# A change to a kernel

A Trainium2 kernel in raw Bass. Each change is traced through the code before it is run; then its result is given, and at the end why.

## The inputs

From the reference program:

~~~python
D_MODEL = 1024
BATCH = 1
SEQ = 256
DEPTH = 2
CONF_WIDTH = 512
CONF_KERNEL = 31
SSM_D_INNER = 1024
SSM_HEADDIM = 64
SSM_HEADS = SSM_D_INNER // SSM_HEADDIM
SSM_GROUPS = 2
SSM_STATE = 128
SSM_CONV = 4
SSM_CHUNK = 128
SSM_XBC = SSM_D_INNER + 2 * SSM_GROUPS * SSM_STATE
ATTN_HEADS = 8
ATTN_HEAD_DIM = 64
ATTN_WIDTH = ATTN_HEADS * ATTN_HEAD_DIM
MOBA_BLOCK = 256
MOBA_TOPK = 3
MOBA_Q_CHUNK = 64
FFN_DENSE = 2816
N_EXPERTS = 8
MOE_TOPK = 2
FFN_EXPERT = 3584
N_BRANCHES = 3
EPS = 1e-6
IN_SPLITS = (2 * CONF_WIDTH, SSM_D_INNER, SSM_XBC, SSM_HEADS, 3 * ATTN_WIDTH, N_BRANCHES * D_MODEL)
IN_WIDTH = 2 * CONF_WIDTH + SSM_D_INNER + SSM_XBC + SSM_HEADS + 3 * ATTN_WIDTH + N_BRANCHES * D_MODEL
kernel_name = 'hybrid_conformer_ssd_moba_moe_block'
~~~

The reference program's inputs, by name, type and shape:

~~~text
x: float32 [1, 256, 1024]
c: float32 [1, 1024]
norm1_w: float32 [2, 1024]
norm2_w: float32 [2, 1024]
ada_w: float32 [2, 1024, 6144]
ada_b: float32 [2, 6144]
w_in: float32 [2, 1024, 8208]
conf_conv_w: float32 [2, 31, 512]
conf_conv_b: float32 [2, 512]
conf_ln_w: float32 [2, 512]
conf_ln_b: float32 [2, 512]
conf_out: float32 [2, 512, 1024]
ssm_conv_w: float32 [2, 4, 1536]
ssm_conv_b: float32 [2, 1536]
ssm_dt_bias: float32 [2, 16]
ssm_A_log: float32 [2, 16]
ssm_D: float32 [2, 16]
ssm_norm_w: float32 [2, 1024]
ssm_out: float32 [2, 1024, 1024]
attn_out: float32 [2, 512, 1024]
mix_out: float32 [2, 1024, 1024]
ffn_w_gate: float32 [1, 1024, 2816]
ffn_w_up: float32 [1, 1024, 2816]
ffn_w_down: float32 [1, 2816, 1024]
moe_router_w: float32 [1, 1024, 8]
moe_router_b: float32 [1, 8]
moe_w_gate: float32 [1, 8, 1024, 3584]
moe_w_up: float32 [1, 8, 1024, 3584]
moe_w_down: float32 [1, 8, 3584, 1024]
final_norm_w: float32 [1024]
~~~

## The kernel

This version passes the check below. Parts that the changes do not touch are left out, as marked.

~~~python
import concourse.bass as bass
from concourse import mybir
from contextlib import ExitStack
P = 128
D_MODEL, SEQ, DEPTH = 1024, 256, 2
KT = D_MODEL // P
TT = SEQ // P
CONF_WIDTH, CONF_TAPS = 512, 31
CT = CONF_WIDTH // P
HEADS_S, GROUPS = 16, 2
DI = 1024
XT = 12
SSM_TAPS = 4
HEADS_A, DH = 8, 64
IN_WIDTH = 8208
DT_COL = 3584
FFN_DENSE, FFN_EXPERT, EXPERTS = 2816, 3584, 8
EPS = 1e-6
NEG = -1e30
PADC = CONF_TAPS - 1
VAL, GLU, Z, XBC, Q, K, V, GATE = 0, 4, 8, 16, 28, 32, 36, 40
W_CHUNKS = 32
LOOPED = 12
ADA_CHUNKS = 24
ADA_FIRST = 8
# ... lines 26 to 33 stand in the diff
R_N1, R_N2, R_ADA, R_CB, R_LW, R_LB, R_SB, R_SN, R_FN = 0, 8, 16, 64, 68, 72, 76, 88, 96
ROWS = 104
def ring_plan():
    order = []
    for l in range(DEPTH):
        order += [("w", l, n) for n in range(W_CHUNKS)]
        order += [("conf", l, a) for a in range(2)] + [("attn", l, a) for a in range(2)]
        order += [("ssm", l, a) for a in range(4)] + [("mix", l, a) for a in range(4)]
        if l == 0:
            for g in range(GD):
                order += [("g", 0, g), ("u", 0, g)] + ([("d", 0, g - 1)] if g else [])
            order += [("d", 0, GD - 1)]
    plan, last, fills, nxt = {}, {}, [0] * SLOTS, 0
    for key in order:
        if key[0] in "gud":
            slot = {"g": 0, "u": 2, "d": 4}[key[0]] + key[2] % 2
        else:
            slot, nxt = nxt % SLOTS, nxt + 1
        fills[slot] += 1
        plan[key] = (slot, fills[slot], last.get(slot))
        last[slot] = key
    return order, plan, last, fills
def expert_units():
    order = []
    for g in range(GE):
        order += [("g", g, 0), ("g", g, 1), ("u", g, 0), ("u", g, 1)]
        if g:
            order += [("d", g - 1, 0), ("d", g - 1, 1)]
    order += [("d", GE - 1, 0), ("d", GE - 1, 1)]
    return order, {key: n for n, key in enumerate(order)}
def trunk(nc, x, c, norm1_w, norm2_w, ada_w, ada_b, w_in, conf_conv_w, conf_conv_b, conf_ln_w, conf_ln_b, conf_out,
# ... lines 65 to 71 left out
    UNIT, AT = expert_units()
    moe_w_gate, moe_w_up, moe_w_down = moe_w_gate[0], moe_w_up[0], moe_w_down[0]
    ctx = ExitStack()
    with ctx:
# ... lines 76 to 122 left out
        ps = ctx.enter_context(nc.psum_tensor("ps", [P, 8, 512], fp32))
# ... lines 124 to 133 left out
        hmx = proj[:, 0:8, :].rearrange("p (b j) n -> p b j n", b=2)
        hmt = proj[:, 0:8, :].rearrange("p (b j) n -> p b (j n)", b=2)
        ysb = proj[:, 8:16, :].rearrange("p (t a) n -> p t (a n)", t=TT)
        xg = proj[:, 16:24, :]
# ... lines 138 to 141 left out
        silx = proj[:, 38:42, :].rearrange("p (b j) n -> p b (j n)", b=2)
        hst = proj[:, 42:46, :].rearrange("p (b j) n -> p b (j n)", b=2)
# ... lines 144 to 166 left out
        unit_s = sem("expert_unit_consumed")
        esil_s = sem("expert_silu")
        ehm_s = sem("expert_h_mid")
        eht_s = sem("expert_h_transposed")
        ehte_s = sem("expert_h_T_ready")
# ... lines 172 to 271 left out
        ye_s = sem("y_evacuated")
# ... lines 273 to 277 left out
        HM0 = 2
        DN0 = 2
        CF0 = 2
        def released(key):
            kind, l, a = key
            if kind == "w":
                return proj_s, W_CHUNKS * l + a + 1
            if kind == "conf":
                return om_s, 16 * l + 2 * a + 2
            if kind == "attn":
                return om_s, 16 * l + 4 + 2 * a + 2
            if kind == "ssm":
                return om_s, 16 * l + 8 + a + 1
            if kind == "mix":
                return om_s, 16 * l + 12 + a + 1
            if kind in "gu":
                return gu_s, 2 * a + 2
            return dn_s, DN0 + a + 1
        def slot_of(key):
            s, n, _ = PLAN[key]
            return s, 16 * n
        def wide(s):
            return ring[:, s, :].rearrange("p (k n) -> p k n", k=8)
        def half(s):
            return ring[:, s, :].rearrange("p (k n) -> p k n", k=4)
        def rows2(s):
            return ring[:, s, :].rearrange("p (j n) -> p j n", j=2)
        def cols4(u):
# ... lines 306 to 311 stand in the diff
                if i == len(SIZES) - 1:
                    body(SIZES[i])
                    return
                with eng.If(count <= SIZES[i]):
                    body(SIZES[i])
                with eng.Else():
                    at(i + 1)
                    eng.nop()
            at(0)
        @block.sync
        def _(sp):
            def columns(w, col, width):
                return w[:, col:col + width].rearrange("(k p) n -> p k n", p=P)
            sp.dma_start(crow, c[0].rearrange("(m p) -> m p", p=P)).then_inc(c_in_s, 16)
            for a in range(ADA_FIRST):
                if a == 2:
                    sp.dma_start(x_in[:, 0, :], x[0, 0:P, :]).then_inc(x_in_s, 16)
                    sp.dma_start(x_in[:, 1, :], x[0, P:2 * P, :]).then_inc(x_in_s, 16)
                if a == ADA_FIRST - 1:
                    sp.wait_ge(aacc_s, 1)
                sp.dma_start(ada_first[a].rearrange("p (k n) -> p k n", k=KT), columns(ada_w[0], 256 * a, 256)
                             ).then_inc(afirst[a], 16)
            for key in ORDER:
                kind, l, a = key
                s, _, before = PLAN[key]
                if before is not None:
                    sp.wait_ge(*released(before))
                if kind == "w":
                    src, dst = columns(w_in[l], 256 * a + (HEADS_S if 256 * a >= DT_COL else 0), 256), wide(s)
                elif kind == "conf":
                    src, dst = columns(conf_out[l], 512 * a, 512), half(s)
                elif kind == "attn":
                    src, dst = columns(attn_out[l], 512 * a, 512), half(s)
                elif kind == "ssm":
                    src, dst = columns(ssm_out[l], 256 * a, 256), wide(s)
                elif kind == "mix":
                    src, dst = columns(mix_out[l], 256 * a, 256), wide(s)
                elif kind == "g":
                    src, dst = columns(ffn_w_gate[0], 256 * a, 256), wide(s)
                elif kind == "u":
                    src, dst = columns(ffn_w_up[0], 256 * a, 256), wide(s)
                else:
                    src, dst = ffn_w_down[0][256 * a:256 * a + 256, :].rearrange("(j p) n -> p j n", p=P), rows2(s)
                sp.dma_start(dst, src).then_inc(full[s], 16)
            def expert_load(e, u):
                kind, g, h = UNIT[u]
                if kind == "d":
# ... lines 359 to 361 left out
                else:
                    w = moe_w_gate if kind == "g" else moe_w_up
                    sp.dma_start(cols4(u), w[ds(e, 1)].rearrange("e (k p) n -> p (e k) n", p=P)[:, 4 * h:4 * h + 4,
# ... lines 365 to 381 left out
            with sp.Fori(0, EXPERTS - 1) as e:
                for u in range(EXP_SLOTS, UNITS):
                    sp.wait_ge(unit_s, e * UNITS + (u - EXP_SLOTS + 1))
                    expert_load(e, u)
                for u in range(EXP_SLOTS):
                    sp.wait_ge(unit_s, e * UNITS + (UNITS + u - EXP_SLOTS + 1))
                    expert_load(e + 1, u)
            for u in range(EXP_SLOTS, UNITS):
                sp.wait_ge(unit_s, (EXPERTS - 1) * UNITS + u - EXP_SLOTS + 1)
                expert_load(EXPERTS - 1, u)
            for q in range(2 * TT):
                sp.wait_ge(o_s, q + 1)
                t, cols = q % 2, slice((q // 2) * 512, (q // 2 + 1) * 512)
                sp.dma_start(out[0, t * P:(t + 1) * P, cols], o_tm[:, t, cols]).then_inc(od_s, 16)
            sp.wait_ge(od_s, 16 * 2 * TT)
        @block.gpsimd
        def _(pool):
# ... lines 399 to 430 left out
            for n in range(ADA_FIRST, DEPTH * ADA_CHUNKS):
# ... lines 432 to 437 left out
                for half_k in (4, 2, 1):
# ... lines 439 to 441 left out
                    dst = w[:, 0:half_k, :] if half_k > 1 else aacc[:, a, :].unsqueeze(1)
                    last = g.tensor_tensor(dst, w[:, 0:half_k, :], w[:, half_k:2 * half_k, :], ALU.add)
# ... lines 444 to 447 left out
        def param_loads(layer):
            def rows(v):
                return v.rearrange("(m p) -> m p", p=P)
            for l in (layer,):
                for src, r in ((norm1_w[l], R_N1), (norm2_w[l], R_N2), (ada_b[l], R_ADA), (conf_conv_b[l], R_CB),
                               (conf_ln_w[l], R_LW), (conf_ln_b[l], R_LB), (ssm_conv_b[l], R_SB),
                               (ssm_norm_w[l], R_SN), (final_norm_w, R_FN)):
                    v = rows(src)
# ... lines 456 to 469 left out
        def _(pe):
            mm = nc.tensor.matmul
# ... lines 472 to 488 left out
            def norm_sums(ni):
                for k in range(KT):
                    if k % 2 == 0:
                        pe.wait_ge(sq_s, KT // 2 * ni + k // 2 + 1)
                    last = mm(ps[:, 2, 0:SEQ], ones[:, :], sq[:, k, :], start=(k == 0), stop=(k == KT - 1))
# ... lines 494 to 506 left out
            def w_chunk(l, n, s, fill):
                pe.wait_ge(full[s], fill)
                for j in range(2):
                    for k in range(KT):
                        last = mm(ps[:, n % 2, j * SEQ:(j + 1) * SEQ], wide(s)[:, k, j * P:(j + 1) * P], hT[:, k, :],
                                  start=(k == 0), stop=(k == KT - 1))
                last.then_inc(proj_s, 1)
            def scores(l, h):
# ... lines 515 to 518 left out
                mm(ps[:, 3 + h % 2, 0:P], q[:, 0:P], k[:, 0:P], start=True, stop=True)
                mm(ps[:, 3 + h % 2, P:P + SEQ], q[:, P:SEQ], k[:, :], start=True, stop=True).then_inc(sc_s, 1)
# ... lines 521 to 526 left out
            def pv(l, h):
# ... lines 528 to 531 left out
                mm(ps[p0:p0 + DH, 7, c0:c0 + SEQ], v_tm[:, 0, h * DH:(h + 1) * DH], pT[:, h % 2, 0:SEQ],
                   start=True, stop=False)
                mm(ps[p0:p0 + DH, 7, c0 + P:c0 + SEQ], v_tm[:, 1, h * DH:(h + 1) * DH], pT[:, h % 2, SEQ:384],
                   start=False, stop=True).then_inc(pv_s, 1)
            def acum_bcast(l, k):
# ... lines 537 to 539 left out
                for r in range(4):
                    h = 4 * hb + r
                    last = mm(ps[:, 3 + k % 2, r * P:(r + 1) * P], dts[:, 4, cc, h:h + 1].broadcast_to([P, P]),
                              triu[:, :], start=True, stop=True)
                last.then_inc(bc_s, 1)
            def y_batch(l, k):
# ... lines 546 to 549 left out
                for r in range(4):
                    h = 4 * hb + r
                    p0, c0 = DH * (h % 2), (r // 2) * SEQ + cc * P
                    dst = ps[p0:p0 + DH, 5 + hb % 2, c0:c0 + P]
                    last = mm(dst, xdt[:, cc, h * DH:(h + 1) * DH], seg[:, k % 2, r, :], start=True, stop=(cc == 0))
                    if cc == 1:
                        last = mm(dst, prev[:, hb // 2, (h % 8) * DH:(h % 8 + 1) * DH], cdec[:, r, :],
                                  start=False, stop=True)
                last.then_inc(y_s, 1)
            def out_pair(l, idx, s, view, kk, cols, rhs):
# ... lines 560 to 562 left out
                for j in range(2):
                    for k in range(kk):
                        last = mm(ps[:, idx % 2, j * SEQ:(j + 1) * SEQ], view(s)[:, k, (cols + j) * P:(cols + j + 1) * P],
                                  rhs[:, k, :], start=(k == 0), stop=(k == kk - 1))
                last.then_inc(om_s, 1)
            def gate_up(g_slot, u_slot, j, x_src, n, first=False):
                for w, c0 in ((g_slot, 0), (u_slot, SEQ)):
                    for k in range(KT):
                        if first and w == g_slot:
                            pe.wait_ge(h_s, KT + k + 1)
                        last = mm(ps[:, j, c0:c0 + n], wide(w)[:, k, j * P:(j + 1) * P], x_src[:, k, 0:n],
                                  start=(k == 0), stop=(k == KT - 1))
                last.then_inc(gu_s, 1)
            def down(slot, b, n, first, stop):
                for j in range(2):
                    for t in range((n + P - 1) // P):
                        rows = min(P, n - t * P)
                        for hf in range(2):
                            dst = ps[0:rows, 2 + 2 * t + hf, :] if rows > HALF else ps[HALF * hf:HALF * hf + rows, 4, :]
                            last = mm(dst, hm[:, b, j, t * P:t * P + rows],
                                      rows2(slot)[:, j, hf * 512:(hf + 1) * 512],
                                      start=(first and j == 0), stop=(stop and j == 1))
                last.then_inc(dn_s, 1)
            for l in range(DEPTH):
# ... lines 587 to 591 left out
                for t in range(TT):
                    for k in range(KT):
                        if t == 0:
                            pe.wait_ge(h_s, 2 * KT * l + k + 1)
                        last = mm(ps[:, 2, 256 + t * HEADS_S:256 + (t + 1) * HEADS_S], hT[:, k, t * P:(t + 1) * P],
# ... lines 597 to 611 left out
                for k in range(CT):
                    last = mm(ps[:, 2, 0:SEQ], ones[:, :], cacc[:, k, :], start=(k == 0), stop=(k == CT - 1))
# ... lines 614 to 629 left out
                for cc in range(TT):
                    mm(ps[:, 2, 336 + cc * HEADS_S:336 + (cc + 1) * HEADS_S], triu[:, :], dts[:, 4, cc, :],
                       start=True, stop=True)
                mm(ps[:, 2, 368:384], ones[:, :], dts[:, 4, 0, :], start=True, stop=True).then_inc(ac_s, 1)
# ... lines 634 to 636 left out
                for k in range(CT):
                    last = mm(ps[:, 2, 0:SEQ], ones[:, :], csq[:, k, :], start=(k == 0), stop=(k == CT - 1))
# ... lines 639 to 644 left out
                for i in range(12):
                    w_next(20 + i)
                    if i == 0:
                        pe.wait_ge(xse_s, 5 * (l + 1))
                        for g in range(GROUPS):
                            for cc in range(TT):
                                last = mm(ps[:, 7, (2 * g + cc) * P:(2 * g + cc + 1) * P],
# ... lines 652 to 672 left out
                    if i == 4:
                        pe.wait_ge(xd_s, l + 1)
                        for g in range(GROUPS):
                            mm(ps[:, 5 + g, :], b_tm[:, g, :], xdtd[:, g * 512:(g + 1) * 512],
# ... lines 677 to 684 left out
                for idx in range(4):
# ... lines 686 to 692 left out
                    if idx == 2:
                        pe.wait_ge(gsq_s, 2 * (l + 1))
                        for g in range(GROUPS):
                            for k in range(4):
                                last = mm(ps[:, 7, g * SEQ:(g + 1) * SEQ], ones[:, :], ysq[:, 4 * g + k, :],
# ... lines 698 to 714 left out
                if l == 0:
# ... lines 716 to 734 left out
                    pe.wait_ge(ye_s, 1)
                    pe.wait_ge(ared_s, ADA_CHUNKS)
                    for m in range(KT):
                        pe.wait_ge(cf_s, m + 1)
                        for t in range(TT):
                            last = nc.tensor.transpose(ps[:, 6 + m % 2, t * P:(t + 1) * P],
                                                       ysb[:, t, m * P:(m + 1) * P], ident[:, :])
                        last.then_inc(c_s, 1)
            for t in range(TT):
                for k in range(KT):
                    if t == 0:
                        pe.wait_ge(h_s, 3 * KT + k + 1)
                    last = mm(ps[:, 0, t * EXPERTS:(t + 1) * EXPERTS], hT[:, k, t * P:(t + 1) * P], rw[:, k, :],
# ... lines 748 to 756 left out
            mm(ps[:, 1, 0:8], striu[:, :], mask[:, 0, :], start=True, stop=True)
            mm(ps[:, 1, 8:16], ones[:, :], mask[:, 0, :], start=True, stop=False)
            mm(ps[:, 1, 8:16], striu[:, :], mask[:, 1, :], start=False, stop=True)
            mm(ps[:, 1, 16:24], ones[:, :], mask[:, 0, :], start=True, stop=False)
            mm(ps[:, 1, 16:24], ones[:, :], mask[:, 1, :], start=False, stop=True).then_inc(cum_s, 1)
            C_BASE, PER = KT, 1 + 2 * KT
            def gather(free_at, n):
                for m in range(KT):
                    pe.wait_ge(cf_s, free_at + m)
                    for t in range(TT):
                        last = mm(ps[:, 6 + (m + 1) % 2, 0:n], h_tm[:, t, m * P:(m + 1) * P], p_m[:, t, 0:n],
                                  start=(t == 0), stop=(t == TT - 1))
                    last.then_inc(c_s, 1)
            pe.wait_ge(htm_s, TT)
            pe.wait_ge(p_s, 1)
            gather(CF0 + C_BASE - 1, SEQ)
            pe.wait_ge(rk_s, 2)
            C1 = C_BASE + KT
            def scatter(n, free_at):
                slot_tiles = (n + P - 1) // P
                for m in range(KT):
                    pe.wait_ge(cf_s, free_at + m)
                    for st in range(slot_tiles):
                        rows = min(P, n - st * P)
                        last = mm(ps[:, 6 + (m + 1) % 2, 0:SEQ], ysb[0:rows, st, m * P:(m + 1) * P],
                                  pgT[0:rows, st, :], start=(st == 0), stop=(st == slot_tiles - 1))
                    last.then_inc(c_s, 1)
            with pe.Fori(0, EXPERTS) as e:
                count = pe.value_load(cnt[0:1, ds(e + 1, 1)], min_val=0, max_val=SEQ)
                before = pe.value_load(cnt[0:1, ds(e, 1)], min_val=0, max_val=SEQ)
                after = pe.value_load(cnt[0:1, ds(e + 2, 1)], min_val=0, max_val=SEQ)
                pe.wait_ge(cf_s, e * PER + CF0 + C1)
                E0, S0, W0, L0 = e * UNITS, e * GE, e * (3 * GE), e * (4 * GE)
                def arrived(key):
                    u = AT[key]
# ... lines 792 to 811 stand in the diff
                        product("g", g, 0)
                    def up(g):
                        if g:
                            pe.wait_ge(ehm_s, S0 + g)
                        product("u", g, 1)
                    def h_transpose(g):
                        pe.wait_ge(ehm_s, S0 + g + 1)
                        for c in range(width // P):
                            last = nc.tensor.transpose(ps[:, 4 + g % 2, c * P:(c + 1) * P],
                                                       hst[:, g % 2, c * P:(c + 1) * P], ident[:, :])
                        last.then_inc(eht_s, 1)
                    def down_rows(g):
# ... lines 824 to 838 stand in the diff
                    for g in range(1, GE):
                        gate(g)
                        h_transpose(g - 1)
                        up(g)
                        if g == 1:
                            scatter_before()
                        down_rows(g - 1)
                    h_transpose(GE - 1)
                    prepare(n)
                    down_rows(GE - 1)
                    pe.sem_inc(wgu_s, 3 * GE)
                def weights_stationary(n):
                    def tile(g, j):
                        if g or j > 1:
                            pe.wait_ge(whm_s, L0 + 4 * g + j - 1)
                        for kind, c0 in (("g", 0), ("u", SEQ)):
                            for h in range(2):
                                w = cols4(arrived((kind, g, h)) if j == 0 else AT[kind, g, h])
                                for k in range(4):
                                    last = mm(ps[:, j % 2, c0:c0 + n], w[:, k, j * P:(j + 1) * P], xg[:, 4 * h + k, 0:n],
                                              start=(h == 0 and k == 0), stop=(h == 1 and k == 3))
                                if j == 3:
                                    last.then_inc(unit_s, 1)
                        if j < 3:
                            last.then_inc(wgu_s, 1)
                    def down_wide(g):
# ... lines 865 to 878 stand in the diff
                        for j in range(4):
                            tile(g, j)
                        if g == 1:
                            scatter_before()
                        if g:
                            down_wide(g - 1)
                    prepare(n)
                    down_wide(GE - 1)
                    pe.sem_inc(eht_s, GE)
                def expert(n):
                    if n <= P:
                        rows_stationary(n)
                    else:
                        weights_stationary(n)
                def scatter_before():
                    pe.wait_ge(ye_s, e + 1)
                    by_size(pe, before, lambda slots: scatter(slots, e * PER + CF0 + C1 - 1))
                def prepare(n):
                    slot_tiles = (n + P - 1) // P
                    pe.wait_ge(pg_s, e + 1)
                    pe.wait_ge(cf_s, e * PER + CF0 + C1 + KT)
                    for st in range(slot_tiles):
                        for t in range(TT):
                            last = nc.tensor.transpose(ps[:, 6, st * SEQ + t * P:st * SEQ + (t + 1) * P],
                                                       pg_m[:, t, st * P:(st + 1) * P], ident[:, :])
                    last.then_inc(c_s, 1)
                    pe.wait_ge(p_s, e + 2)
                    with pe.If(after <= P):
# ... lines 907 to 911 left out
            pe.wait_ge(ye_s, EXPERTS + 1)
# ... lines 913 to 922 left out
        def _(act):
            a_ = nc.scalar.activation
            def norm_squares(ni):
                for i in range(KT // 2):
# ... lines 927 to 930 left out
                    elif ni == 2:
                        act.wait_ge(cf_s, CF0 + 2 * i + 2)
                    else:
                        act.wait_ge(cf_s, CF0 + 2 * KT + (1 + 2 * KT) * EXPERTS + 2 * i + 2)
                    a_(sq[:, 2 * i:2 * i + 2, :], xT[:, 2 * i:2 * i + 2, :], ACT.Square).then_inc(sq_s, 1)
            act.wait_ge(ctr_s, 1)
            a_(ccol[:, :], ps[:, 7, 0:KT], ACT.Silu).then_inc(ccol_s, 1)
            for l in range(DEPTH):
                for dst, src in param_loads(l):
                    act.dma_start(dst, src).then_inc(par_s[l], 16)
                if l == 0:
                    act.wait_ge(xtr_s, 1)
                    for b in range(4):
                        last = a_(xT[:, 2 * b:2 * b + 2, :], ps[:, b, :].rearrange("p (a b) -> p a b", a=2), ACT.Copy)
                    last.then_inc(x_s, 1)
                    norm_squares(0)
            def norm(ni):
                if ni:
                    norm_squares(ni)
                act.wait_ge(var_s, ni + 1)
                a_(rs[:, 1, :], rs[:, 0, :], ACT.Sqrt).then_inc(sd_s, 1)
            def shift(ni, factor, shift_cols):
                for m in range(KT):
                    act.wait_ge(nx_s, KT * ni + m + 1)
                    a_(hT[:, m, :], sq[:, m, :], ACT.Identity, bias=shift_cols[:, m:m + 1],
                       scale=factor[:, m:m + 1]).then_inc(h_s, 1)
            def evac(l, n):
                act.wait_ge(proj_s, W_CHUNKS * l + n + 1)
# ... lines 959 to 974 stand in the diff
                shift(2 * l, acolw[:, 0, :], modc[:, 0:KT])
                act.wait_ge(dtin_s, l + 1)
                a_(dts[:, 1, :, :], dts[:, 1, :, :], ACT.Exp, scale=-1.0).then_inc(dtexp_s, 1)
                a_(alog[:, l, :], alog[:, l, :], ACT.Exp).then_inc(dtexp_s, 1)
                act.wait_ge(dtexp_s, 2 * l + 2)
                a_(dts[:, 2, :, :], dts[:, 1, :, :], ACT.Ln, bias=1.0).then_inc(dtln_s, 1)
                for n in range(4):
                    evac(l, n)
                act.wait_ge(ev_s, 2 + W_CHUNKS * l + 4)
                a_(proj[:, GLU:GLU + CT, :], proj[:, GLU:GLU + CT, :], ACT.Sigmoid).then_inc(sig_s, 1)
                for n in range(4, 17):
                    evac(l, n)
                for q in range(3):
                    act.wait_ge(xv_s, 3 * l + q + 1)
                    a_(xc[:, 4 * q:4 * q + 4, :], xc[:, 4 * q:4 * q + 4, :], ACT.Silu).then_inc(xsil_s, 1)
                evac(l, 17)
                a_(proj[:, Z:Z + 8, :], proj[:, Z:Z + 8, :], ACT.Silu).then_inc(zs_s, 1)
                act.wait_ge(cx_s, l + 1)
                a_(csq[:, :, :], cacc[:, :, :], ACT.Square).then_inc(csq_s, 1)
                evac(l, 18)
                for q in range(4):
                    act.wait_ge(xst_s, 5 * l + q + 1)
                    a_(xs_tm[:, q // 2, (q % 2) * 512:(q % 2 + 1) * 512], ps[:, 3 + q, :],
                       ACT.Copy).then_inc(xse_s, 1)
                act.wait_ge(xst_s, 5 * l + 5)
                a_(b_tm[:, :, :], ps[:, 7, 0:SEQ].rearrange("p (a b) -> p a b", a=2), ACT.Copy).then_inc(xse_s, 1)
                act.wait_ge(acs_s, l + 1)
                a_(dec[:, 1, :], dec[:, 0, :], ACT.Exp).then_inc(dcy_s, 1)
                evac(l, 19)
                act.wait_ge(cvr_s, l + 1)
                a_(rs[:, 1, :], rs[:, 0, :], ACT.Sqrt).then_inc(csd_s, 1)
                act.wait_ge(cn_s, l + 1)
                for m in range(CT):
                    last = a_(cacc[:, m, :], cacc[:, m, :], ACT.Silu, bias=pcol[:, l, R_LB + m:R_LB + m + 1],
                              scale=pcol[:, l, R_LW + m:R_LW + m + 1])
                last.then_inc(cu_s, 1)
                def lmat_exp(k):
                    act.wait_ge(seg_s, 8 * l + k + 1)
                    if k % 2:
                        a_(cdec[:, :, :], ps[:, 3 + k % 2, :].rearrange("p (a b) -> p a b", a=4), ACT.Exp)
                    a_(seg[:, k % 2, :, :], seg[:, k % 2, :, :], ACT.Exp).then_inc(ls_s, 1)
                for i in range(12):
                    if 1 <= i <= 4:
                        for h in (2 * i - 2, 2 * i - 1):
                            b = h % 2
                            act.wait_ge(mx_s, HEADS_A * l + h + 1)
                            a_(sc[:, b, 0:P], sc[:, b, 0:P], ACT.Exp, bias=smx[:, b, 1, 0:1], accum_out=smx[:, b, 2, 0:1])
                            a_(sc[:, b, P:384], sc[:, b, P:384], ACT.Exp, bias=smx[:, b, 1, 1:2],
# ... lines 1023 to 1026 left out
                    if i == 0:
                        for t in range(TT):
                            act.wait_ge(vt_s, 2 * l + t + 1)
                            a_(v_tm[:, t, :], ps[:, 5 + t, :], ACT.Copy).then_inc(vtm_s, 1)
                    if 1 <= i <= 4:
                        for h in (2 * i - 2, 2 * i - 1):
                            act.wait_ge(ptr_s, HEADS_A * l + h + 1)
                            a_(pT[:, h % 2, :], ps[:, 5 + h % 2, 0:384], ACT.Copy).then_inc(pte_s, 1)
                    if i == 4:
                        for g in range(GROUPS):
                            act.wait_ge(stt_s, 2 * l + g + 1)
                            a_(prev[:, g, :], ps[:, 5 + g, :], ACT.Copy).then_inc(prev_s, 1)
                lmat_exp(7)
                act.wait_ge(ev_s, 2 + W_CHUNKS * (l + 1))
                for g in range(3):
                    a_(proj[:, GATE + 8 * g:GATE + 8 * g + 8, :], proj[:, GATE + 8 * g:GATE + 8 * g + 8, :],
                       ACT.Sigmoid).then_inc(gate_s, 1)
                for g in range(GROUPS):
                    act.wait_ge(yz_s, 4 * l + 2 * g + 2)
                    a_(ysq[:, 4 * g:4 * g + 4, :], proj[:, Z + 4 * g:Z + 4 * g + 4, :], ACT.Square).then_inc(gsq_s, 1)
                act.wait_ge(gv_s, l + 1)
                a_(gr[:, 1, :, :], gr[:, 0, :, :], ACT.Sqrt).then_inc(gsd_s, 1)
                norm(2 * l + 1)
                shift(2 * l + 1, acolw[:, 1, :], modc[:, 24:32])
                if l == 0:
                    for T in range(2 * GD):
                        act.wait_ge(gu_s, T + 1)
                        a_(sil[:, T % 2, :], ps[:, T % 2, 0:SEQ], ACT.Silu).then_inc(sil_s, 1)
                    act.wait_ge(dn_s, DN0 + GD)
                    evac_y(SEQ)
            for t in range(TT):
                act.wait_ge(htr_s, t + 1)
                for hf in range(2):
                    last = a_(h_tm[:, t, hf * 512:(hf + 1) * 512], ps[:, 2 + 2 * t + hf, :], ACT.Copy)
                last.then_inc(htm_s, 1)
            act.wait_ge(re_s, 1)
            a_(rt[:, 8, :, 1:2], rt[:, 8, :, 0:1], ACT.Exp).then_inc(rx_s, 1)
            act.wait_ge(rk_s, 2)
            with act.Fori(0, EXPERTS) as e:
                count = act.value_load(cnt[0:1, ds(e + 1, 1)], min_val=0, max_val=SEQ)
                E0, S0, W0, L0 = e * UNITS, e * GE, e * (3 * GE), e * (4 * GE)
                def rows_silu(g, width):
                    act.wait_ge(unit_s, E0 + AT["g", g, 1] + 1)
                    if g >= 2:
                        act.wait_ge(ehm_s, S0 + g - 1)
                    a_(silx[:, g % 2, 0:width], ps[:, 0, 0:width], ACT.Silu).then_inc(esil_s, 1)
                def rows_h_T(g, width):
                    act.wait_ge(eht_s, S0 + g + 1)
                    if g >= 2:
                        act.wait_ge(unit_s, E0 + AT["d", g - 2, 1] + 1)
# ... lines 1077 to 1083 stand in the diff
                            rows_h_T(g - 1, width)
                        rows_h_T(GE - 1, width)
                        act.sem_inc(wsil_s, 4 * GE)
                    else:
                        for g in range(GE):
                            for j in range(4):
                                if j < 3:
                                    act.wait_ge(wgu_s, W0 + 3 * g + j + 1)
                                else:
                                    act.wait_ge(unit_s, E0 + AT["u", g, 1] + 1)
                                if g or j > 1:
                                    act.wait_ge(whm_s, L0 + 4 * g + j - 1)
                                a_(silx[:, j % 2, 0:n], ps[:, j % 2, 0:n], ACT.Silu).then_inc(wsil_s, 1)
                        act.sem_inc(esil_s, GE)
                        act.sem_inc(ehte_s, GE)
                    act.wait_ge(unit_s, E0 + UNITS)
                    evac_y(n)
                by_size(act, count, expert)
            norm(2 * DEPTH)
            for m in range(KT):
                act.wait_ge(nx_s, KT * 2 * DEPTH + m + 1)
                a_(hT[:, m, :], sq[:, m, :], ACT.Copy, scale=pcol[:, 0, R_FN + m:R_FN + m + 1]).then_inc(h_s, 1)
            for q in range(2 * TT):
                act.wait_ge(fin_s, q + 1)
                a_(o_tm[:, q % 2, (q // 2) * 512:(q // 2 + 1) * 512], ps[:, 4 + q, :], ACT.Copy).then_inc(o_s, 1)
        @block.vector
        def _(dve):
            v = nc.vector
            steps = [0]
            def then_wait(ins):
                steps[0] += 1
                ins.then_inc(vst, 1)
                dve.wait_ge(vst, steps[0])
# ... lines 1117 to 1144 left out
            def ada_reduce(l, q, dst):
                dve.wait_ge(atr_s, ADA_CHUNKS // 2 * l + q + 1)
                v.tensor_reduce(dst[:, 4 * q:4 * q + 4],
                                ps[:, ADA_BANK[l] + q % 2, :].rearrange("p (a b) -> p a b", a=4),
                                AX.X, ALU.add).then_inc(ared_s, 1)
            def modulation_bias(l, q0, q1, src):
                dve.wait_ge(ared_s, ADA_CHUNKS // 2 * l + q1)
                c0, c1 = 4 * q0, 4 * q1
                then_wait(v.tensor_tensor(modc[:, c0:c1], src[:, c0:c1], pcol[:, l, R_ADA + c0:R_ADA + c1], ALU.add))
            def factor(l, part):
                s0, w0 = (8, R_N1) if part == 0 else (32, R_N2)
                then_wait(v.scalar_tensor_tensor(acolw[:, part, :], modc[:, s0:s0 + KT], 1.0,
# ... lines 1157 to 1379 left out
            for pick, (m_, mask_) in enumerate(((2, 10), (3, 11))):
# ... lines 1381 to 1398 left out
                last = v.tensor_scalar(p_m[:, t, :], slot_f[:, :], key9[:, t, 0:1], None, ALU.is_equal)
            last.then_inc(p_s, 1)
            v.memset(pgT[:, :, :], 0.0)
            for m in range(KT):
                dve.wait_ge(c_s, KT + m + 1)
                v.tensor_copy(xg[:, m, :], ps[:, 6 + (m + 1) % 2, 0:SEQ]).then_inc(cf_s, 1)
            dve.wait_ge(rx_s, 1)
            then_wait(v.tensor_scalar(rt[:, 8, :, 2:3], rt[:, 8, :, 1:2], 1.0, None, ALU.add))
            then_wait(v.reciprocal(rt[:, 8, :, 3:4], rt[:, 8, :, 2:3]))
            then_wait(v.tensor_tensor(rt[:, 8, :, 4:5], rt[:, 8, :, 1:2], rt[:, 8, :, 3:4], ALU.mult))
            then_wait(v.tensor_tensor(R[13], R[10], rt[:, 8, :, 3:4].broadcast_to([P, TT, EXPERTS]), ALU.mult))
            then_wait(v.tensor_tensor(R[14], R[11], rt[:, 8, :, 4:5].broadcast_to([P, TT, EXPERTS]), ALU.mult))
            then_wait(v.tensor_tensor(gate9[:, :, 0:EXPERTS], R[13], R[14], ALU.add))
            C1, PER = 2 * KT, 1 + 2 * KT
            def merge(products):
                for m in range(KT):
                    dve.wait_ge(c_s, products(m))
                    v.scalar_tensor_tensor(xT[:, m, :], ps[:, 6 + (m + 1) % 2, 0:SEQ], modc[:, 40 + m:41 + m],
                                           xT[:, m, :], ALU.mult, ALU.add).then_inc(cf_s, 1)
            with dve.Fori(0, EXPERTS) as e:
                count = dve.value_load(cnt[0:1, ds(e + 1, 1)], min_val=0, max_val=SEQ)
                after = dve.value_load(cnt[0:1, ds(e + 2, 1)], min_val=0, max_val=SEQ)
                for t in range(TT):
                    v.tensor_scalar(p_m[:, t, :], slot_f[:, :], key9[:, t, ds(e + 1, 1)], None, ALU.is_equal)
                    last = v.tensor_scalar(pg_m[:, t, :], slot_f[:, :], key9[:, t, ds(e, 1)], gate9[:, t, ds(e, 1)],
                                           ALU.is_equal, ALU.mult)
                last.then_inc(pg_s, 1)
                dve.wait_ge(pg_s, e + 1)
# ... lines 1427 to 1433 stand in the diff
                        if g >= 2:
                            dve.wait_ge(eht_s, S0 + g - 1)
                        v.tensor_tensor(hst[:, g % 2, 0:width], silx[:, g % 2, 0:width], ps[:, 1, 0:width],
                                        ALU.mult).then_inc(ehm_s, 1)
                        if g == 1:
                            merge_before()
                    prepared(n)
                    dve.sem_inc(whm_s, 4 * GE)
                def wide_hidden(n):
                    for g in range(GE):
                        for j in range(4):
                            dve.wait_ge(wsil_s, L0 + 4 * g + j + 1)
                            if g >= 2 and j == 0:
                                dve.wait_ge(unit_s, E0 + AT["d", g - 2, 1] + 1)
                            v.tensor_tensor(hmx[:, g % 2, j, 0:n], silx[:, j % 2, 0:n], ps[:, j % 2, SEQ:SEQ + n],
                                            ALU.mult).then_inc(whm_s, 1)
                        if g == 1:
                            merge_before()
                    prepared(n)
                    dve.sem_inc(ehm_s, GE)
                def expert(n):
                    if n <= P:
                        rows_hidden(n)
                    else:
                        wide_hidden(n)
                def merge_before():
                    merge(lambda m: e * PER + C1 + 1 + m)
                def prepared(n):
                    dve.wait_ge(c_s, e * PER + C1 + KT + 1)
                    st = (n + P - 1) // P
                    v.tensor_copy(pgT[:, 0:st, :], ps[:, 6, 0:st * SEQ].rearrange("p (a b) -> p a b", a=st)).then_inc(cf_s, 1)
                    with dve.If(after <= P):
                        tokens(P)
                    with dve.Else():
                        tokens(SEQ)
                def tokens(width):
                    for m in range(KT):
                        dve.wait_ge(c_s, e * PER + C1 + KT + 2 + m)
                        v.tensor_copy(xg[:, m, 0:width], ps[:, 6 + (m + 1) % 2, 0:width]).then_inc(cf_s, 1)
# ... lines 1473 to 1480 left out
def kernel(**inputs):
# ... lines 1482 to 1486 left out
    for name in _INS:
        a = np.ascontiguousarray(inputs[name])
        arrays[f"in_{name}"] = a
        args.append(nc.dram_tensor(f"in_{name}", a.shape, mybir.dt.from_np(a.dtype), kind="ExternalInput").ap())
    out = nc.dram_tensor("out_0", (1, SEQ, D_MODEL), mybir.dt.float32, kind="ExternalOutput").ap()
# ... lines 1492 to 1494 left out
~~~

## The check

Each version is built for the chip and then run in the instruction-level simulator with its race detector on. The run must end, and the outputs must be finite and agree with the reference within bounds. A version can fail by a data race, a semaphore race, a deadlock, NaN or inf, wrong values, a read of memory that it has not written, or a refusal by the build. The simulator fills memory that was never written with NaN and refuses most reads of bytes that still belong to an earlier tile.

## Change 1, to the kernel above

~~~diff
--- before.py
+++ after.py
@@ -26,8 +26,8 @@
 SLOTS = 6
 ADA_SLOTS = 2
 ADA_BANK = (3, 6)
-HALF = 64
-SIZES = (HALF, 128, 160, 192, 256)
+HALF, QUARTER = 64, 32
+SIZES = (HALF, 96, 128, 160, 256)
 GD, GE = FFN_DENSE // 256, FFN_EXPERT // 512
 UNITS = 6 * GE
 EXP_SLOTS = 14
@@ -306,6 +306,18 @@
             return eslot[u % EXP_SLOTS].rearrange("p (k n) -> p k n", k=4)
         def rows1(u):
             return eslot[u % EXP_SLOTS].rearrange("p (j n) -> p j n", j=2)
+        def y_bank(tile, t0, rows, c):
+            if rows == P:
+                return ps[:, 2 + 2 * tile + c, :], slice(512 * c, 512 * (c + 1))
+            width, bank = 8 * rows, 4 if tile else 2 + t0 // HALF
+            return ps[rows * c:rows * (c + 1), bank, 0:width], slice(width * c, width * (c + 1))
+        def token_blocks(n):
+            blocks, first = [], 0
+            for size in (P, P, HALF, QUARTER):
+                if n - first >= size:
+                    blocks.append((first, size))
+                    first += size
+            return blocks
         block = ctx.enter_context(nc.Block())
         def by_size(eng, count, body):
             def at(i):
@@ -792,20 +804,19 @@
                     pe.wait_ge(efull[u % EXP_SLOTS], e * (16 * (UNITS // EXP_SLOTS)) + 16 * (u // EXP_SLOTS + 1))
                     return u
                 def rows_stationary(n):
-                    width = 256 if n == HALF else 512
+                    blocks, width = token_blocks(n), 4 * n
                     def product(kind, g, bank):
-                        for h in range(2):
-                            w = cols4(arrived((kind, g, h)))
-                            for k in range(4):
-                                lhs = xg[:, 4 * h + k, 0:n]
-                                first, stop = h == 0 and k == 0, h == 1 and k == 3
-                                if n == HALF:
-                                    for c in range(2):
-                                        last = mm(ps[HALF * c:HALF * (c + 1), bank, 0:256], lhs,
-                                                  w[:, k, 256 * c:256 * (c + 1)], start=first, stop=stop)
-                                else:
-                                    last = mm(ps[:, bank, :], lhs, w[:, k, :], start=first, stop=stop)
-                            last.then_inc(unit_s, 1)
+                        for t0, rows in blocks:
+                            for h in range(2):
+                                w = cols4(arrived((kind, g, h)) if t0 == 0 else AT[kind, g, h])
+                                for k in range(4):
+                                    for c in range(P // rows):
+                                        last = mm(ps[rows * c:rows * (c + 1), bank, 4 * t0:4 * (t0 + rows)],
+                                                  xg[:, 4 * h + k, t0:t0 + rows],
+                                                  w[:, k, 4 * rows * c:4 * rows * (c + 1)],
+                                                  start=(h == 0 and k == 0), stop=(h == 1 and k == 3))
+                                if t0 + rows == n:
+                                    last.then_inc(unit_s, 1)
                     def gate(g):
                         if g:
                             pe.wait_ge(esil_s, S0 + g)
@@ -824,15 +835,15 @@
                         pe.wait_ge(ehte_s, S0 + g + 1)
                         for h in range(2):
                             w = rows1(arrived(("d", g, h)))
-                            for i in range(2):
-                                j = 2 * h + i
-                                for c in range(2):
-                                    if n == HALF:
-                                        dst, h0 = ps[HALF * c:HALF * (c + 1), 2, :], i * P + h * HALF
-                                    else:
-                                        dst, h0 = ps[:, 2 + c, :], j * P
-                                    last = mm(dst, hmt[:, g % 2, h0:h0 + n], w[:, i, 512 * c:512 * (c + 1)],
-                                              start=(g == 0 and j == 0), stop=(g == GE - 1 and j == 3))
+                            for t0, rows in blocks:
+                                for i in range(2):
+                                    j = 2 * h + i
+                                    part, chunk = j * P // (4 * rows), j % (4 * rows // P)
+                                    h0 = 4 * t0 + chunk * P + part * rows
+                                    for c in range(max(2, P // rows)):
+                                        dst, cols = y_bank(0, t0, rows, c)
+                                        last = mm(dst, hmt[:, g % 2, h0:h0 + rows], w[:, i, cols],
+                                                  start=(g == 0 and j == 0), stop=(g == GE - 1 and j == 3))
                             last.then_inc(unit_s, 1)
                     gate(0)
                     up(0)
@@ -865,14 +876,12 @@
                         pe.wait_ge(whm_s, L0 + 4 * g + 4)
                         for h in range(2):
                             w = rows1(arrived(("d", g, h)))
-                            for i in range(2):
-                                j = 2 * h + i
-                                for t in range(2):
-                                    rows = min(P, n - t * P)
-                                    for c in range(2):
-                                        dst = (ps[0:rows, 2 + 2 * t + c, :] if rows > HALF
-                                               else ps[HALF * c:HALF * c + rows, 4, :])
-                                        last = mm(dst, hmx[:, g % 2, j, t * P:t * P + rows], w[:, i, 512 * c:512 * (c + 1)],
+                            for t, (t0, rows) in enumerate(token_blocks(n)):
+                                for i in range(2):
+                                    j = 2 * h + i
+                                    for c in range(max(2, P // rows)):
+                                        dst, cols = y_bank(t, t0, rows, c)
+                                        last = mm(dst, hmx[:, g % 2, j, t0:t0 + rows], w[:, i, cols],
                                                   start=(g == 0 and j == 0), stop=(g == GE - 1 and j == 3))
                             last.then_inc(unit_s, 1)
                     for g in range(GE):
@@ -959,16 +968,10 @@
                 a_(proj[:, 2 * n:2 * n + 2, :], ps[:, n % 2, :].rearrange("p (a b) -> p a b", a=2),
                    ACT.Copy).then_inc(ev_s, 1)
             def evac_y(n):
-                if n == HALF:
-                    for hf in range(2):
-                        last = a_(ysb[0:HALF, 0, hf * 512:(hf + 1) * 512], ps[HALF * hf:HALF * (hf + 1), 2, :], ACT.Copy)
-                    last.then_inc(ye_s, 1)
-                    return
-                for t in range((n + P - 1) // P):
-                    rows = min(P, n - t * P)
-                    for hf in range(2):
-                        src = ps[0:rows, 2 + 2 * t + hf, :] if rows > HALF else ps[HALF * hf:HALF * hf + rows, 4, :]
-                        last = a_(ysb[0:rows, t, hf * 512:(hf + 1) * 512], src, ACT.Copy)
+                for t0, rows in token_blocks(n):
+                    for c in range(max(2, P // rows)):
+                        src, cols = y_bank(t0 // P, t0 % P, rows, c)
+                        last = a_(ysb[t0 % P:t0 % P + rows, t0 // P, cols], src, ACT.Copy)
                 last.then_inc(ye_s, 1)
             for l in range(DEPTH):
                 norm(2 * l)
@@ -1077,7 +1080,7 @@
                     a_(hmt[:, g % 2, 0:width], ps[:, 4 + g % 2, 0:width], ACT.Copy).then_inc(ehte_s, 1)
                 def expert(n):
                     if n <= P:
-                        width = 256 if n == HALF else 512
+                        width = 4 * n
                         rows_silu(0, width)
                         for g in range(1, GE):
                             rows_silu(g, width)
@@ -1427,7 +1430,7 @@
                 dve.sem_inc(p_s, 1)
                 E0, S0, L0 = e * UNITS, e * GE, e * (4 * GE)
                 def rows_hidden(n):
-                    width = 256 if n == HALF else 512
+                    width = 4 * n
                     for g in range(GE):
                         dve.wait_ge(esil_s, S0 + g + 1)
                         dve.wait_ge(unit_s, E0 + AT["u", g, 1] + 1)
~~~

### Trace

1. Hunks in order.
 - Constants: `SIZES` goes to (64, 96, 128, 160, 256), and `QUARTER` is 32. 192 disappears and 96 appears.
 - `y_bank` picks a PSUM bank (2 to 5), partitions and model columns for an output block. `token_blocks` cuts n into blocks.
 - `product`: banks 0 and 1, `xg`, weight slots, `unit_s`.
 - `down_rows`: banks 2 and 3, `hmt`, `unit_s`.
 - `down_wide`: banks 2 to 5, `hmx`.
 - `evac_y`: banks 2 to 5 into `ysb`, `ye_s`.
 - ScalarE `expert` and VectorE `rows_hidden`: `width = 4 * n` on `silx`, `hst`, `hmt`.

2. `token_blocks` by hand over (128, 128, 64, 32).
 - 64 gives (0,64); 96 gives (0,64),(64,32); 128 gives (0,128).
 - 160 gives (0,128),(128,32); 256 gives (0,128),(128,128).
 - Every block list sums to n, so `if t0 + rows == n` is true for exactly the last block. A count of 161 to 192 now lands in 256, whose path already existed.

3. `product` at n=96, addresses.
 - Block (0,64): c=0,1 write `ps[64c:64c+64, bank, 0:256]` from `w[:, k, 256c:256c+256]`.
 - Block (64,32): c=0..3 write `ps[32c:32c+32, bank, 256:384]` from `w[:, k, 128c:128c+128]`, with stationary `xg[:, 4h+k, 64:96]`.
 - All 128 partitions of columns 0:384 are written, and `width` is 384. At n=128 there is one c, columns 0:512. At n=64 there are two, columns 0:256, as before.

4. Does block 1's `start` destroy block 0? The Trainium skill's PSUM page says that a first matmul clears written bits over the bank in the quadrants it touches, and leaves the data. The block loop is outermost, so all eight accumulation steps of block 0 have been issued before block 1 starts, and PSUM writes land in issue order. Inside a block, different c values own different quadrants, so c=1's start does not touch c=0's bits. Block 0's sums are complete and stay.

5. Weight arrival and `unit_s` at n=96. Block 0 calls `arrived` for h=0 and then h=1; block 1 uses `AT[kind, g, h]` without a wait, on data already awaited. Increments come only in block 1: one after h=0, one after h=1. A unit is released after its last reader.
 - Does holding h=0 until after h=1 arrives block the loader? The load of u waits for consumption of u-14, while the product needs only two adjacent units of fourteen slots. No cycle.
 - Per expert: 4 increments per g from products and 2 from downs, 6·GE = 42 = `UNITS`. ScalarE's `unit_s, E0 + UNITS` still matches.

6. Readers of banks 0 and 1. `rows_silu` waits for `AT["g", g, 1] + 1`, which is the h=1 increment of the last block, so both blocks are in. `gate(g)` waits `esil_s, S0 + g`, and `up(g)` waits `ehm_s, S0 + g`, before either bank is overwritten. `silx` and `hst` hold 2·256 = 512 columns per buffer; 384 fits.

7. Transposes. `range(width // P)` is 3 at n=96, columns 0:384 of bank 4+g%2. `rows_h_T` copies 0:384 into `hmt`, whose buffer is 1024 wide. Transposed column chunk·128 + partition:
 - Block 0: source partition 64·part + token, hidden index 256·part + 128·chunk + row, hence j = 2·part + chunk. Code: part = j·128//256, chunk = j%2, `h0` = chunk·128 + part·64. For j=3, h0 = 192. Correct.
 - Block 1: 4·rows = 128, so part = j and chunk = j%1 = 0; `h0` = 256 + 32j. j=3 gives 352:384, the end of the copied range. Correct.
 - n=128: part = 0, chunk = j, h0 = 128j. n=64: j = 2h+i gives i·128 + 64h, the old formula.

8. `down_rows` outputs at n=96. Block 0: `width` 512, bank 2 + 0 = 2, partitions 64c, columns 512c, c=0,1. Block 1: width 256, bank 2 + 64//64 = 3, partitions 32c, columns 256c, c=0..3. The `start` is at g=0, j=0, once per bank and quadrant, and no other group opens in those bank quadrants through g=6. Separate banks keep the two long-lived accumulations apart.

9. `down_wide` at n=160. t=1 has rows=32, so bank 4, `ps[32c:32c+32, 4, 0:256]`, c=0..3, stationary `hmx[:, g%2, j, 128:160]`, columns 256c. `tile` and `wide_hidden` fill 0:160. At n=256, t=1 gives banks 4 and 5. Consistent with banks 2 and 3 for tile 0.

10. `evac_y`. For (64,32): `y_bank(0, 64, 32, c)` is bank 3 again, destination `ysb[64:96, 0, 256c:256c+256]`. For (128,32): `y_bank(1, 0, 32, c)` is bank 4, destination `ysb[0:32, 1, ...]`. The writer passes t0 unreduced with tile 1, but that branch ignores t0, so writer and reader agree. For (128,128) both give `2 + 2 * tile + c`. The dense call `evac_y(SEQ)` reads banks 2 to 5, where `down` with n=256 writes by the same formula; the call to `down` itself is left out.

11. Can bank 4 of a 160 expert be overwritten before its evacuation? The next expert's `h_transpose(0)` precedes `scatter_before`'s `ye_s` wait. However it waits `ehm_s`, produced after `esil_s`, and `rows_silu(0)` follows `evac_y` in ScalarE's strict FIFO. Banks 2 and 3 are rewritten in `down_rows(0)`, after `pe.wait_ge(ye_s, e + 1)`. Both close.

12. `ysb` reuse: can `evac_y` overwrite rows the previous scatter is reading? The scatter runs at g=1 on TensorE, and `evac_y` waits for all 42 units, whose later matmuls follow it in order. The next scatter at n=96 reads `ysb[0:96, 0]` and `pgT[0:96, 0]`. Rows 0:64 and 64:96 come from step 10 across 1024 columns, and `prepared` copies the full 128 partitions of `pgT`. No unwritten row is read.

13. `xg` columns 64:96 at n=96: `tokens(P)` or the first 256-wide gather wrote them. `prepare` is issued after all products of the expert. Columns beyond the count are zero products of `p_m`, so padding is harmless.

14. Legality. New output starts are 32 and 96 with 32 columns of the array. The Trainium skill's TensorE page lists output starts 0/32/64/96 for column tiles, and its PSUM page allows different column tiles in one bank; all contractions in these matmuls use 128 partitions, so no row tiles mix. ScalarE reads 32 partitions from PSUM in fp32 and writes SBUF at 64 or 0; the old code's reads also moved between partition starts. The skill does not state a limit for ScalarE's partition shift, leaving a small build doubt about start 96.

15. `width = 4 * n` on ScalarE and VectorE gives 256, 384, 512 for the row path, matching TensorE's `width`. All three engines use the shared `SIZES` (VectorE's dispatch is left out), so 96 takes the `n <= P` branch everywhere.

16. Weighing: no fault was found in addresses, counts or order. The riskiest new access is the 32-row block at n=96, in columns 256:384 of banks 0/1 and its `h0` unpacking; `h0 = 4 * t0 + chunk * P + part * rows` closes it. The remaining doubt is a builder limit on partition 96. The forecast is a pass.

Verdict before the run: it passes the check (chance of passing: 85 in 100).

### Result

The version passed the check. It also gave the right result on a Trainium2 chip.

## Why change 1 passed

A near version failed with a data race:

~~~text
PsumBankConflict: PSUM bank conflict (core 0): Activation READ(ps) and the earlier PE WRITE(ps) both use PSUM bank 5, partitions 0-31, and nothing orders them: the earlier instruction is PE instruction #2851 and engine Activation is only synchronized with PE instructions through #2842.
Prior Instruction I-4699 :  PE Matmult out=[dt.float32@ps_set+2688:[[4096, 32], [1, 128]]] in=[dt.float32@extra_set:[[2048, 128], [1, 128]], dt.float32@proj_set+4160:[[16384, 128], [1, 32]]] start_tensor_calc=True stop_tensor_calc=False tile_size=(128, 32) tile_position=(0, 0) 
[cut]
~~~

From that version to this one (the hunks that bear on the fault; 3 others are left out):

~~~diff
--- before.py
+++ after.py
@@ -307,8 +307,4 @@
         def rows1(u):
             return eslot[u % EXP_SLOTS].rearrange("p (j n) -> p j n", j=2)
-        def gu_bank(which, t0, rows):
-            return ps[:, 5, which * P:which * P + P] if t0 else ps[:, which, 0:4 * rows]
-        def t_bank(n, g):
-            return 4 if n == 96 else 4 + g % 2
         def y_bank(tile, t0, rows, c):
             if rows == P:
@@ -811,14 +807,15 @@
                     blocks, width = token_blocks(n), 4 * n
                     def product(kind, g, bank):
-                        for h in range(2):
-                            w = cols4(arrived((kind, g, h)))
-                            for t0, rows in blocks:
+                        for t0, rows in blocks:
+                            for h in range(2):
+                                w = cols4(arrived((kind, g, h)) if t0 == 0 else AT[kind, g, h])
                                 for k in range(4):
                                     for c in range(P // rows):
-                                        last = mm(gu_bank(bank, t0, rows)[rows * c:rows * (c + 1), :],
+                                        last = mm(ps[rows * c:rows * (c + 1), bank, 4 * t0:4 * (t0 + rows)],
                                                   xg[:, 4 * h + k, t0:t0 + rows],
                                                   w[:, k, 4 * rows * c:4 * rows * (c + 1)],
                                                   start=(h == 0 and k == 0), stop=(h == 1 and k == 3))
-                            last.then_inc(unit_s, 1)
+                                if t0 + rows == n:
+                                    last.then_inc(unit_s, 1)
                     def gate(g):
                         if g:
@@ -1072,23 +1069,22 @@
                 count = act.value_load(cnt[0:1, ds(e + 1, 1)], min_val=0, max_val=SEQ)
                 E0, S0, W0, L0 = e * UNITS, e * GE, e * (3 * GE), e * (4 * GE)
-                def rows_silu(g, n):
+                def rows_silu(g, width):
                     act.wait_ge(unit_s, E0 + AT["g", g, 1] + 1)
                     if g >= 2:
                         act.wait_ge(ehm_s, S0 + g - 1)
-                    for t0, rows in token_blocks(n):
-                        last = a_(silx[:, g % 2, 4 * t0:4 * (t0 + rows)], gu_bank(0, t0, rows), ACT.Silu)
-                    last.then_inc(esil_s, 1)
-                def rows_h_T(g, n):
+                    a_(silx[:, g % 2, 0:width], ps[:, 0, 0:width], ACT.Silu).then_inc(esil_s, 1)
+                def rows_h_T(g, width):
                     act.wait_ge(eht_s, S0 + g + 1)
                     if g >= 2:
                         act.wait_ge(unit_s, E0 + AT["d", g - 2, 1] + 1)
-                    a_(hmt[:, g % 2, 0:4 * n], ps[:, t_bank(n, g), 0:4 * n], ACT.Copy).then_inc(ehte_s, 1)
+                    a_(hmt[:, g % 2, 0:width], ps[:, 4 + g % 2, 0:width], ACT.Copy).then_inc(ehte_s, 1)
                 def expert(n):
                     if n <= P:
-                        rows_silu(0, n)
+                        width = 4 * n
+                        rows_silu(0, width)
                         for g in range(1, GE):
-                            rows_silu(g, n)
-                            rows_h_T(g - 1, n)
-                        rows_h_T(GE - 1, n)
+                            rows_silu(g, width)
+                            rows_h_T(g - 1, width)
+                        rows_h_T(GE - 1, width)
                         act.sem_inc(wsil_s, 4 * GE)
                     else:
~~~

The easiest break is ScalarE reading the gate sums while TensorE already computes the up product. `rows_silu` starts once `unit_s` shows the second gate unit consumed. Apart from the arrival of its weights, `up(g)` waits at most for `ehm_s` of the previous g, so nothing orders it behind the current Silu.

What keeps this legal is the destination `ps[rows * c:rows * (c + 1), bank, 4 * t0:4 * (t0 + rows)]`. Both blocks of a gate stay in bank 0 and both blocks of an up in bank 1. The waits on `esil_s` and `ehm_s` then guard each bank before its next use.

The near version's `gu_bank` sent the 32-token block of both products to bank 5, gate at columns 0:128 and up at 128:256. The message's write is at 2688 = 5·512 + 128 with stationary offset 4160 = 16·256 + 64: the first up matmul of tokens 64 to 96. The ScalarE instruction is cut off; likely it is the Silu of the gate block. The columns differ, yet the Trainium skill's PSUM page makes collisions go by bank and 32-partition quadrant, as the message does.

Sharing a bank between blocks brings a second risk, not run here: a later `start` clearing an open group's bits. Putting `for t0, rows in blocks:` outside the h loop finishes block 0 first.

The trace in hindsight. Steps 4 and 6 decided it: blocks run one after the other within a bank, and each bank's waits precede its overwriting. Step 6 did not spell out that ScalarE reads bank 0 while TensorE writes bank 1, the overlap that the near version broke.

The 42 units, the offsets 192 and 352:384, and the bank choices recount correctly. Step 13's claim about zero products and step 15's about the dispatch of `expert` on VectorE, and also on TensorE, rest on left-out lines; step 10 notes that the call to `down` is left out. The doubt in steps 14 and 16 about partition start 96 and ScalarE's partition shift is settled for the build, which accepted the kernel.

To carry over. When a change moves matmul blocks between PSUM banks, check for each bank and quadrant whether one engine can read one product while TensorE writes another, disjoint columns included. Where blocks share a bank and quadrant, check also that one accumulation ends before the next `start`.
